# A change to a kernel

A Trainium2 kernel in raw Bass. Each change is traced through the code before it is run; then its result is given, and at the end why.

## The inputs

From the reference program:

~~~python
D_MODEL = 1024
BATCH = 1
SEQ = 512
DEPTH = 1
HEAD_DIM = 64
NA_HEADS = 8
NA_WIDTH = NA_HEADS * HEAD_DIM
NA_ROWS = 8
NA_COLS = 16
GRID_W = 64
DIL_PAIRS = ((128, 1), (512, 4), (2048, 16))
NB_GROUPS = len(DIL_PAIRS)
NB_HEADS_PER_GROUP = 4
NB_HEADS = NB_GROUPS * NB_HEADS_PER_GROUP
NB_WIDTH = NB_HEADS * HEAD_DIM
ALIBI_MAX_EXP = 8.0
LOCAL_QBLOCK = 64
D_FF = 2816
N_IN = 3 * NA_WIDTH + 3 * NB_WIDTH + 2 * D_MODEL
NORM_EPS = 1e-6
ATTN_SCALE = HEAD_DIM ** -0.5
DEPTH_2 = 2
PLE_DIM = 256
ROPE_THETA = 10000.0
EPS = 1e-6
NEG_INF = -1e30
A_HEADS = 8
A_KV_GROUPS = 2
A_CMP_LEN = 32
A_CMP_STRIDE = 16
A_CMP_HIDDEN = 256
A_SEL_LEN = 64
A_TOPK = 16
A_WINDOW = 512
A_Q_CHUNK = 128
A_FORCE_BONUS = 1e4
B_HEADS = 8
B_KV_HEADS = 2
B_WINDOW = 128
B_BLOCK = 128
C_HEADS = 8
C_Q_RANK = 256
C_KV_RANK = 256
C_NOPE = 64
C_ROPE = 32
C_V = 64
C_Q_BLOCK = 128
D_FF_2 = int(math.ceil(8 * D_MODEL / 3 / 256)) * 256
A_Q = A_HEADS * HEAD_DIM
A_KV = A_KV_GROUPS * HEAD_DIM
def setup_inputs(seed=0):
    out = dict(first_inputs(seed))
    for name, value in second_inputs(seed + 1).items():
        if name != "x":
            out[name + "_2"] = value
    return out
def setup_inputs(seed=0):
    import zlib
    import numpy as np
    out = dict(_drawn_inputs(seed))
    spreads = {}
    factors = {'ffn2_post_g': 3.46,
     'mix_norm_2': 4.234,
     'a_cmp_pos_k_2': 8.0,
     'b_sinks_2': 8.0,
     'c_q_norm_2': 8.0,
     'c_kv_norm_2': 8.0,
     'ple_norm_2': 7.033}
    for name, (base, spread) in spreads.items():
        noise = np.random.default_rng([zlib.crc32(name.encode()), seed]).standard_normal(out[name].shape)
        drawn = base * np.exp(spread * noise) if base else spread * noise
        out[name] = jnp.asarray(drawn.astype(out[name].dtype))
    for name, factor in factors.items():
        out[name] = (out[name] * factor).astype(out[name].dtype)
    return out
~~~

## The kernel

This version passes the check below. Parts that the changes do not touch are left out, as marked.

~~~python
from contextlib import ExitStack
import numpy as np
import concourse.bass as bass
from concourse import mybir
F32 = mybir.dt.float32
F32R = mybir.dt.float32r
I32 = mybir.dt.int32
ALU = mybir.AluOpType
ACT = mybir.ActivationFunctionType
AX = mybir.AxisListType.X
T = 512
DM = 1024
KC = 8
FF = 2816
FC = 22
EPS = 1e-6
NEG = -1e30
BIG = 3e38
BASE = 16512
K = 1024
# ... lines 21 to 35 left out
NRAW, NSPL, NMISC, NSWAP = 3, 4, 12, 4
# ... lines 37 to 39 left out
    def then_inc(self, *a):
        return self
    def wait_ge(self, *a):
        return self
    def matmul(self, *a, **k):
        return self
# ... lines 46 to 53 left out
    def tensor_tensor(self, *a, **k):
        return self
    def tensor_scalar(self, *a, **k):
        return self
# ... lines 58 to 76 left out
    def wait_ge(self, *events):
        for ev in events:
            if ev is None or (self.dry and not isinstance(ev, list)):
                continue
            if isinstance(ev, list):
                self.wait_ge(*ev)
                continue
            for sem, v in self.at[ev]:
                if v > self.met.get(sem, 0):
                    self.met[sem] = v
                    self.eng.wait_ge(self.sems[sem], v)
    def then_inc(self, ins, sem, *events):
        self.count[sem] += 1
        for ev in events:
            self.at[ev] = [(sem, self.count[sem])]
        return ins.then_inc(self.sems[sem], 1)
# ... lines 93 to 95 left out
    def __init__(self, bufs, oldest=False):
        self.bufs = bufs
        self.given = [0] * len(bufs) if oldest else None
        self.gives = 0
        self.free = [[] for _ in bufs]
        self.n = 0
        self.out = set()
    def take(self):
        while self.n % len(self.bufs) in self.out:
            assert len(self.out) < len(self.bufs)
            self.n += 1
        if self.given:
            self.n = min((k for k in range(len(self.bufs)) if k not in self.out), key=lambda k: self.given[k])
        i = self.n % len(self.bufs)
        self.n += 1
        self.out.add(i)
        return i, self.bufs[i], self.free[i]
    def give(self, i, *events):
        self.free[i] = list(events)
        self.gives += 1
        if self.given:
            self.given[i] = self.gives
        self.out.remove(i)
class Plan:
# ... lines 120 to 135 left out
        self.split_to = -1
# ... lines 137 to 140 left out
    def step(self, kind, **k):
        k["kind"], k["n"] = kind, len(self.steps)
        self.steps.append(k)
        return k["n"]
# ... lines 145 to 149 left out
    def landing(self, sem):
        self.landed[sem] = self.landed.get(sem, 0) + 16
        ev = ("land", sem, self.landed[sem])
        self.at[ev] = [(sem, self.landed[sem])]
        return ev
# ... lines 155 to 157 left out
        before = ("land", sem, self.landed[sem]) if sem in self.landed else None
# ... lines 159 to 173 left out
        self.xT = t([128, KC, T], 0)
# ... lines 175 to 180 left out
        self.gn = t([128, len(GAINS), KC], o)
        self.gcn = t([128, 8], o + 416)
        self.gh = t([128, 2, KC], o + 448)
        self.ones = t([128, 128], o + 512)
        self.acc = t([128, T], o + 1024)
        self.rstd = t([128, T], o + 3 * K)
        self.st = t([128, 256], o + 5 * K)
        self.tmp = Ring([t([128, T], o + (6 + 2 * i + 2 * (i > 5)) * K) for i in range(7)])
        assert o + 22 * K + BASE <= 229368
        self.Sr = Ring([t([128, T], RA + (78 + 2 * i) * K) for i in range(5)] + [t([128, T], o + 18 * K)])
        banks = [self.nc.alloc_psum_tensor(f"bk{i}", [128, T], F32) for i in range(8)]
        self.PB = Ring(banks[0:4])
        self.OB = Ring(banks[4:8], oldest=True)
        self.half = self.st[:, 240:248]
        self.vt = self.st[:, 232:240]
        self.nv = self.st[:, 248:256]
        self.acc_free = None
        self.acc_tok = None
        self.last_square = None
        self.v_free = None
        self.v_tok = None
        self.rf_tok = None
        self.nv_tok = None
        self.oT_free = None
    def unit(self, name, m, c0, n, ahead=2):
        u = len(self.units)
        self.units.append((name, m, c0, n))
        self.split_to = max(self.split_to, u + ahead)
        return u, self.spl[u % NSPL][:, 0, 0:n], self.spl[u % NSPL][:, 1, 0:n]
    def stream(self, ahead, on=("act", "dve")):
        u = len(self.units) - 1
        self.step("stream", load_to=u + ahead + 2, split_to=u + ahead, on=on)
    def dense(self, parts, xs, M=128, ring=None):
        b, bank, bt = (ring or self.PB).take()
# ... lines 215 to 221 left out
    def abreast(self, names, xs, cut=1):
# ... lines 223 to 249 left out
    def square_in(self, src, first, *t, on="pool"):
        if first:
            n = self.step("square", src=src, q=None, f=self.acc_free, t=list(t))
            return (n, "a"), (n, "a")
        i, q, f = self.tmp.take()
        n = self.step("square", src=src, q=q, f=f, t=list(t), acc_t=self.acc_tok, on=on)
        if on == "sums":
            self.last_square = (i, q, (n, "a"))
            return self.acc_tok, (n, "a")
        self.tmp.give(i, (n, "p"))
        return (n, "p"), (n, "a")
    def rms(self, width, tok, dst, free, n=4, squares=(), summed=None):
        got, held = [], []
        summed = [] if summed is None else summed
        def first():
            b, bank, bt = self.PB.take()
            late, self.last_square = (None if squares else self.last_square), None
            s = self.step("var", bank=bank, bt=bt, tok=tok, cols=n, width=width, v_free=self.v_free,
                          accs=squares or [[self.acc]], late=late and late[1:])
            if late:
                self.tmp.give(late[0], (s, "pe"))
            summed.append((s, "pe"))
            if not squares:
                self.acc_free = (s, "pe")
            held.append((b, bank, (s, "d")))
            self.sums_bank = held[-1]
            self.v_tok = (s, "p")
        def second(nv=0, dst=dst, at=0):
            b, bank, bt = held.pop() if held else self.PB.take()
            s = self.step("rstd", bank=bank, bt=bt, dst=dst, free=free, v=self.v_tok, nv=nv, at=at, behind=None)
            self.v_free = [(s, "pe"), (s, "nv")] if nv else (s, "pe")
            self.PB.give(b, (s, "a"))
            got.append((s, "a"))
            return s, bank
        return first, second, got
# ... lines 285 to 290 left out
        first, second, got = self.rms(DM, self.acc_tok, self.rstd[:], self.vec_now(), n=n)
# ... lines 292 to 319 left out
    def embed(self, l, m0, ps_at, w_at, free, raw_at=None):
        ps = self.tile([128, 2, 2, T], ps_at, F32R)
        ws = self.tile([128, 2, 2, 2, 256], w_at, F32R)
        raw, ready, sums = [], [], {}
# ... lines 324 to 346 left out
            n = self.step("dense", bank=bank[:], bt=bt, parts=[(None, tiles)], load_to=-1, split_to=-1)
# ... lines 348 to 357 left out
    def postnorm(self, gain, ft, xt, gi, product, store, n=4):
        first, second, got = self.rms(DM, self.acc_tok, self.rstd[:], self.vec_now())
        self.stream(4, on=("act",))
# ... lines 361 to 363 left out
        self.stream(4, on=("dve",))
# ... lines 365 to 393 left out
        free = self.now()
# ... lines 395 to 540 left out
    def gates(self, name, ms, H, sooner=()):
# ... lines 542 to 560 left out
            n = self.step("dense", bank=bank[:], bt=bt, parts=[(u, tiles[2 * k:2 * k + 2])], load_to=u + 4, split_to=u + 2,
                          first=k == 0, last=k == 3)
# ... lines 563 to 590 left out
        for half in (0, 1):
# ... lines 592 to 612 left out
    def project(self, name, m, xs, dst, free, view=lambda a: a, M=128):
        return self.evacuate(self.PB, *self.dense([(name, m, 0, list(range(8)))], xs, M), dst, free, view=view, M=M)
    def evacuate(self, ring, b, bank, tok, dst, free, view=lambda a: a, M=128):
# ... lines 616 to 625 left out
    def tokens_first(self, name, ncol, per, xs, dst, free, toks_of=None, nk=8, by=None):
# ... lines 627 to 629 left out
        for k0 in range(0, nk, per):
            u, wh, wl = self.unit(name, 0, k0 * ncol, per * ncol)
            ws = []
            for j in range(per):
                xh, xl, xt = xs(k0 + j)
# ... lines 635 to 643 left out
    def go(self):
        D, tile, RA = self.D, self.tile, self.RA
        tmp, PB, OB, st = self.tmp, self.PB, self.OB, self.st
# ... lines 647 to 650 left out
        xt = [self.landing(f"x{c}") for c in range(KC)]
# ... lines 652 to 654 left out
        self.one_tok, self.half_tok, self.gh_tok = ("one", "half", "gh")
        b, bank, _ = OB.take()
# ... lines 657 to 659 left out
        for c in range(KC):
            ht.append(self.gained(0, c, xt[c]))
            if c in START:
# ... lines 663 to 669 stand in the diff
        post, ft = self.add_post(free)
        fetch, halves, product, store = self.embed(0, 0, 40 * K, 32 * K, free)
        self.down("f1_d", FC, xs, post, early=True, at=((2, fetch), (4, halves)))
        xt, ht = self.postnorm(lambda c: self.gh[:, 0, c:c + 1], ft, xt, 2, product, store)
        H = self.hs(ht)
        fr = self.now()
# ... lines 676 to 708 left out
        for h in range(8):
            for qt in range(4):
# ... lines 711 to 715 left out
                def done(t, es, h=h, qt=qt):
# ... lines 717 to 722 left out
                na_us.append(dict(
                    half=h % 2, most=2, w=256, q=lambda h=h, qt=qt, p0=p0: qa[p0:p0 + 64, h // 2, qt * 128:(qt + 1) * 128],
# ... lines 725 to 727 left out
                    scale=0.125, nm=nm(qt * 8 + h), sm=sm(qt * 8 + h), open=opn, done=done,
# ... lines 729 to 736 left out
        fr = self.now()
# ... lines 738 to 748 left out
        for g in range(3):
# ... lines 750 to 769 left out
            for t, hh in order:
# ... lines 771 to 793 left out
                us.append(dict(
                    half=hh % 2, most=4, w=(b - a) * 128,
# ... lines 796 to 800 left out
                    vt=lambda v_t=v_t: v_t, o=lambda t=t, hh=hh, obk=obk: head_out(obk[t][1], hh),
                    sms=dil_cols(S_SM, t, hh), rss=dil_cols(S_RS, t, hh), ot=lambda t=t, obk=obk: obk[t][2]))
            back = [lambda: there.extend(self.gate_back("ga", m) for m in range(2))]
# ... lines 804 to 808 left out
        def sums(n=n):
# ... lines 810 to 812 left out
        fr = self.now()
# ... lines 814 to 831 left out
        free = self.now()
# ... lines 833 to 835 left out
        xt, ht = self.postnorm(lambda c: self.gn[:, 3, c:c + 1], ft, xt, 4, product, store)
        xs = self.ffn("f2", ht, wide=2)
        free = self.now()
        post, ft = self.add_post(free)
        fetch, halves, product, store = self.embed(1, 0, 40 * K, 32 * K, free)
        self.down("f2_d", FC, xs, post, early=True, at=((2, fetch), (4, halves)))
# ... lines 842 to 866 stand in the diff
        rp = self.st[:, 0:63]
        z = (self.step("zero", dst=rp, t=self.now()), "d")
        z = self.load(rp[:, 16:47], D["rpb"], z)
# ... lines 870 to 872 left out
    def rope_tables(self):
# ... lines 874 to 884 left out
        done = []
# ... lines 886 to 903 left out
    def merge(self, mg, fr, branches, group, hooks=None, view=None, there=()):
        toks = [None] * KC
        back = Ring([self.tile([128, T], self.RA + (80 + 2 * i) * K) for i in range(4)])
        back.free = [[fr] for _ in range(4)]
        order = [(m0, n, m) for m0 in range(0, KC, group) for n in range(len(branches)) for m in range(m0, m0 + group)]
        got = []
        def fetch(j):
            if j < len(order):
                _, n, m = order[j]
# ... lines 913 to 944 left out
    def rope(self, bank, b, tok, parts, cs, sn, tr, free, normed=False, then=None, later=False, done=None, rows=(0, 128)):
# ... lines 946 to 955 left out
        before = ("land", sem, self.landed[sem]) if sem in self.landed else None
        r0, r1 = rows
        pairs = [(slice(r0, r1, 2), slice(r0 + 1, r1, 2)), (slice(r0 + 1, r1, 2), slice(r0, r1, 2))]
        for _ in pairs:
# ... lines 960 to 976 left out
    def layer(self, L, xt, ht):
        D, tile, RA = self.D, self.tile, self.RA
        tmp, PB, OB, st = self.tmp, self.PB, self.OB, self.st
        nm, sm, columns, cn = self.nm, self.sm, self.columns, self.cn
        H = self.hs(ht)
        fr = self.now()
        s_ = str(L)
# ... lines 984 to 1026 left out
        def roped(name, m, dst, fr=fr, then=None):
            b, bank, tok = self.dense([(name, m, 0, list(range(8)))], H)
            res = []
            def fn():
                if not rr_t:
                    turned_tables()
                parts = dst if then is not None else [(dst, 0, 128)]
# ... lines 1034 to 1067 left out
        def heads_in(m, later=False, between=None):
            width = 256 if m % 2 else 384
            u, wh, wl = self.unit("cup" + s_, m, 0, 2 * width)
            res = []
            for n, x in ((1, 1), (0, 0), (0, 2))[:width // 128]:
                b, bank, bt = PB.take()
                tiles = []
                for c in range(2):
# ... lines 1076 to 1082 stand in the diff
            def turning():
                places = to_place[m // 2] = []
                def rotated(d):
                    for f in places:
                        f(d)
                    places[:] = [d]
                b, bank, tok = res[2]
                self.rope(bank, b, tok, [(pe[m // 2], 0, 128)], rt_[:, 2, :], rt_[:, 3, :], r_t[2:4], [fr, idle], later=later,
                          done=rotated)
            got = []
            for R, (b, bank, tok) in ((kf, res[0]), (qf, res[1])):
                took = [R[j].take() for j in range(2)]
                w = []
                if later and R is qf:
                    k = self.step("rows", dst=[took[j][1][64 * j:64 * j + 64, :] for j in range(2)],
                                  src=[bank[64 * j:64 * j + 64, :] for j in range(2)],
                                  t=[tok, took[0][2], took[1][2], fr, idle])
                    w = [(k, "d")] * 2
                for j in range(2 - len(w)):
                    k = self.step("copied", dst=took[j][1][64 * j:64 * j + 64, :], src=bank[64 * j:64 * j + 64, :],
                                  t=[tok, took[j][2], fr, idle])
# ... lines 1104 to 1109 stand in the diff
            qt2 = []
            def place(d):
                rows = ((32, 64), (0, 96))[m % 2]
                k = self.step("rows", dst=[tq[1 - j][1][32 + 32 * j:64 + 32 * j, :] for j in range(2)],
                              src=[pe[m // 2][rows[j]:rows[j] + 32, :] for j in range(2)],
# ... lines 1115 to 1132 left out
        for h, qt in [(hp + 4 * j, qt) for hp in range(4) for qt in (0, 2, 1, 3) for j in range(2)]:
# ... lines 1134 to 1143 left out
            def done(t, es, h=h, qt=qt):
# ... lines 1145 to 1160 left out
        fr = self.now()
# ... lines 1162 to 1173 left out
        for qt in range(4):
            for h in range(8):
# ... lines 1176 to 1180 left out
                def done(tok, es, qt=qt, h=h):
# ... lines 1182 to 1190 left out
                us.append(dict(
                    half=h // 4, most=4 if qt == 0 else 2, w=(qt + 1 - a) * 128,
# ... lines 1193 to 1198 left out
                    vt=lambda: v_t, o=lambda qt=qt, h=h: half_out(obk[qt][1], h), extra=extra,
                    sms=columns(S_SM, qt * 8 + h, 1), rss=columns(S_RS, qt * 8 + h, 1), ot=lambda qt=qt: obk[qt][2]))
        k2 = [tile([128, 2, 2, 560], RA + int(o_ * K), F32R) for o_ in (32, 52)]
        w2 = tile([128, 2, 192], RA + 41 * K)
# ... lines 1203 to 1205 left out
        def keys(kv, fr):
# ... lines 1207 to 1214 left out
                kt2[kv].extend(w_)
                return w_[0] + w_[1]
            if kv == 0:
# ... lines 1218 to 1223 stand in the diff
                tmp.give(i, *put(r_, d))
            for g in range(2):
                for p0, sh in ((0, 0), (64, 1)):
# ... lines 1227 to 1231 left out
        fr = self.now()
# ... lines 1233 to 1238 left out
        def squeeze(kv, half):
# ... lines 1240 to 1242 left out
            for j4 in (2 * half, 2 * half + 1):
                u, wh, wl = self.unit("cw1" + s_, kv, j4 * 1024, 1024)
                ws = []
                for jj in range(4):
                    j = j4 * 4 + jj
                    xh, xl = (k2[kv][:, p, :, :].rearrange("p g t -> p (g t)")[:, 2 * j:2 * j + 1089:16] for p in range(2))
# ... lines 1249 to 1256 left out
            def flip():
                i2, yy, f2 = tmp.take()
                b2, bank2, bt2 = OB.take()
                k = self.step("gelu", t=(c, "a"), bank=bank2, bt=bt2,
                              hb=st[:, 160 + 2 * kv:162 + 2 * kv], x=xx, y=yy, f2=f2,
                              h=hids[kv][:].rearrange("p c g n -> p c (g n)")[:, :, 0:69], free=fr)
                OB.give(b2, (k, "b", 1))
                tmp.give(i, (k, "d"))
                tmp.give(i2, (k, "d"))
                hid_t.append((k, "d"))
# ... lines 1267 to 1284 left out
        b, bank, bt = OB.take()
# ... lines 1286 to 1291 left out
        def crossing(hs, last):
            return self.step("cmp_cross", banks=[g[1] for g in got], bts=[g[2] for g in got], qq=qq, qt_=list(qt_), kcm=kcm,
                             kc_t=kc_t, dst=cross, hs=hs, last=last)
        crossing((2, 3, 0), False)
# ... lines 1296 to 1305 stand in the diff
        sg = tile([128, 4, 24], RA + 45 * K)
        sgs = tile([128, 4, 24], RA + 55 * K)
        n = self.step("gates", sg=sg, sgs=sgs, src=va[:, :, 384:408], t=[fr2, v_t])
# ... lines 1309 to 1314 left out
        for qt in range(4):
            for kind in range(2):
                for h in range(8):
# ... lines 1318 to 1352 left out
                    def later(qt=qt, kind=kind, h=h, f_=cmp_scores):
# ... lines 1354 to 1357 left out
                    def done(tok, es, qt=qt, kind=kind, h=h):
# ... lines 1359 to 1382 left out
        fr = self.now()
# ... lines 1384 to 1400 left out
        post, xt, ht = residual(7 + 3 * L, xt)
# ... lines 1402 to 1404 left out
        post, xt, ht = residual(8 + 3 * L, xt)
        self.down("f3" + s_ + "_d", FC, xs, post)
        self.factor()
        H = self.hs(ht)
        fr = self.now()
        if L == 0:
            fetch, halves, product, store = self.embed(1, 4, RA, RA + 8 * K, fr, raw_at=RA + 16 * K)
        new, back, due, ht = [], {}, [], []
        if L == 1:
            self.goal, self.goal_t = tile([128, KC, T], RA), []
        def squares():
            for f in due:
                f()
            due.clear()
# ... lines 1419 to 1422 left out
        def gate(m, bg, gb, tg):
            i, s, f = tmp.take()
            io, o, to = back[m]
            k = self.step("gated", g=gb, tg=tg, o=o, to=to, s=s, f=f, r=self.rf_tok, sum=None)
            PB.give(bg, (k, "g"))
            tmp.give(io, (k, "o"))
            n = self.step("ple", m=m, s=s, t=[(k, "o"), xt[m]])
# ... lines 1430 to 1436 stand in the diff
                                  scale=self.gn[:, 12, m:m + 1])
                    self.goal_t.append((k, "a"))
# ... lines 1439 to 1446 stand in the diff
            if L == 0 and m == 5:
                halves()
            squares()
            if L == 0 and m == KC - 1:
                for j in range(4):
                    product(j)
                ht = [self.gained(9, c, list(new[c]), tg) for c in range(3)]
            if self.factor_due:
                self.late.append(lambda a=(m, bg, gb, tg): gate(*a))
# ... lines 1456 to 1464 stand in the diff
            xt = [[a, b] for a, b in zip(xt, ht)]
            for j in range(4):
                store(j)
            self.factor()
        return xt, ht
# ... lines 1470 to 1487 left out
    src = bank[0:4, 0:256].rearrange("p (k c) -> p k c", k=2)
# ... lines 1489 to 1491 left out
def tensor(e, P):
    pe = e.eng
    def three(o, wh, wl, xh, xl, start, stop):
        pe.matmul(o, wh, xh, start=start, stop=False)
        pe.matmul(o, wh, xl, start=False, stop=False)
        return pe.matmul(o, wl, xh, start=False, stop=stop)
    for s in P.steps:
        kind, n = s["kind"], s["n"]
        if kind == "here":
            e.here((n, "pe"))
        elif kind == "idle_products":
            e.wait_ge(P.one_tok)
            for _ in range(12):
                pe.matmul(s["bank"], P.ones[:], P.ones[:], start=True, stop=True)
        elif kind == "dense":
            e.wait_ge(s["bt"])
            for i, (u, tiles) in enumerate(s["parts"]):
                if u is not None:
                    e.wait_ge(("hi", u), ("lo", u))
                for j, (wh, wl, xh, xl, xt) in enumerate(tiles):
                    e.wait_ge(xt)
                    end = j == len(tiles) - 1
                    last = end and s.get("last", True)
                    ins = three(s["bank"], wh, wl, xh, xl, i == 0 and j == 0 and s.get("first", True),
# ... lines 1516 to 1521 stand in the diff
                u, *planes = s["us"][k][c // per]
                xh, xl, xt = s["xs"][c]
                e.wait_ge(("hi", u), ("lo", u), xt, s["bts"][k])
                wh, wl = (w[:, c % per * 128:(c % per + 1) * 128] for w in planes)
                ins = three(s["banks"][k][:], wh, wl, xh, xl, c == 0, c == KC - 1)
                if c == KC - 1:
                    e.then_inc(ins, "sums", ("used", u), (n, "pe", k))
                elif c % per == per - 1:
                    e.then_inc(ins, "sums", ("used", u))
        elif kind == "tokens":
            u = s["u"]
            e.wait_ge(("hi", u), ("lo", u))
            for i, w in enumerate(s["ws"]):
                e.wait_ge(w["xt"])
                first, last = w["k"] == 0, w["k"] == s["nk"] - 1
                for t in range(4):
                    e.wait_ge(s["bts"][t])
# ... lines 1539 to 1542 left out
                    if t == 3 and i == len(s["ws"]) - 1:
                        e.then_inc(ins, "sums", ("used", u), (n, "pe", t))
                    elif last:
                        e.then_inc(ins, "sums", (n, "pe", t))
        elif kind == "var":
            e.wait_ge(s["bt"], s["tok"], P.one_tok)
# ... lines 1549 to 1560 left out
            e.then_inc(ins, "stats", (n, "pe"))
        elif kind == "flip":
            e.wait_ge(*s["bts"], P.c_tok)
# ... lines 1564 to 1641 left out
        elif kind == "cmp_v":
# ... lines 1643 to 1646 left out
            e.then_inc(ins, "stats", (n, "pe"))
        elif kind == "cmp_cross":
            e.wait_ge(*s["bts"], s["kc_t"])
# ... lines 1650 to 1672 left out
        elif kind == "cmp_value":
            e.wait_ge(s["bt"], s["t"], s["vc_t"])
# ... lines 1675 to 1679 left out
def scalar(e, P):
    act = e.eng
    def halves(s):
        while e.parted <= min(s["split_to"], len(P.units) - 1):
# ... lines 1684 to 1688 left out
            e.then_inc(act.copy(P.spl[u % NSPL][:, 0, 0:n], P.raw[u % NRAW][:, 0:n]), "halves", ("hi", u))
            e.parted += 1
    for s in P.steps:
# ... lines 1692 to 1698 stand in the diff
                halves(s)
        elif kind == "tokens":
            halves(s)
# ... lines 1702 to 1710 left out
        elif kind == "gain":
            e.wait_ge(s["t"], P.g_tok)
            gi, c = s["gi"], s["c"]
            e.then_inc(act.activation(P.hT[:, 0, c, :], P.xT[:, c, :], ACT.Copy, scale=P.gn[:, gi, c:c + 1]), "acts", (n, "a"))
# ... lines 1715 to 1724 left out
        elif kind == "swiglu":
            for w in s["ws"]:
                e.wait_ge((n, "g", w["j"]), w["fe"])
                e.then_inc(act.activation(w["e"][:], w["s"][:], ACT.Tanh, scale=0.5), "acts", (n, "t", w["j"]))
            for w in s["ws"]:
                e.wait_ge((n, "p", w["j"]), s["free"])
                e.then_inc(act.copy(w["hi"], w["s"][:]), "acts", (n, "a", w["j"]))
        elif kind == "split":
            e.wait_ge(s["t"])
            e.then_inc(act.copy(s["hi"], s["src"]), "acts", (n, "a"))
        elif kind == "score":
            for j, b in enumerate(s["bs"]):
                for i, w in enumerate(b["ws"]):
                    S = b["S"][:, w["at"]:w["at"] + w["w"]]
                    e.wait_ge((n, "m", j, i))
                    e.then_inc(act.activation(S, S, ACT.Exp, bias=w["nm"], scale=-1.0, accum_out=w["sm"]), "exps", (n, "e", j, i))
# ... lines 1741 to 1777 left out
        elif kind == "copied":
            e.wait_ge(s["t"])
            e.then_inc(act.activation(s["dst"], s["src"], ACT.Square if s.get("square") else ACT.Copy, scale=s.get("scale", 1.0)),
                       "acts", (n, "a"))
        elif kind == "leave":
            e.wait_ge(s["v"], s["done"], s["f"])
            e.then_inc(act.activation(s["rows"][:, 0, :], s["banks"][0][:], ACT.Copy, scale=P.vt[:, s["t"]:s["t"] + 1]),
                       "acts", (n, 0))
        elif kind == "gelu":
            e.wait_ge((n, "y"))
            y = s["y"][:, 0:140].rearrange("p (c n) -> p c n", c=2)[:, :, 0:69]
            e.then_inc(act.activation(y, y, ACT.Tanh, scale=0.7978845608028654), "acts", (n, "t"))
        elif kind == "cmp_cross":
            if s["last"]:
                e.wait_ge((n, "pe", 0))
                e.then_inc(act.copy(s["dst"][:, 0, :], s["banks"][0][:]), "acts", (n, "a"))
# ... lines 1794 to 1801 left out
        elif kind == "gates":
            e.wait_ge(s["t"])
            e.then_inc(act.activation(s["sg"][:], s["src"], ACT.Tanh, scale=0.5), "acts", (n, "a"))
# ... lines 1805 to 1808 left out
def vector(e, P):
    dve = e.eng
    def rests(s):
        while e.parted <= min(s["split_to"], len(P.units) - 1):
            u = e.parted
            n = P.units[u][3]
            e.wait_ge(("hi", u))
            hi, lo = (P.spl[u % NSPL][:, p, 0:n] for p in range(2))
            e.then_inc(dve.tensor_tensor(lo, P.raw[u % NRAW][:, 0:n], hi.bitcast(F32), ALU.subtract), "rests", ("lo", u))
            e.parted += 1
    def vec(ins, *events):
        return e.then_inc(ins, "vecs", *events)
    for s in P.steps:
        kind, n = s["kind"], s["n"]
        if kind == "here":
            e.here((n, "dve"))
        elif kind == "begin":
            vec(dve.memset(P.ones[:], 1.0), P.one_tok)
            vec(dve.memset(P.half, -0.5), P.half_tok)
# ... lines 1828 to 1834 stand in the diff
                rests(s)
        elif kind == "square":
            if s["q"] is not None and s["on"] == "dve":
                e.wait_ge((n, "a"), s["acc_t"])
                vec(dve.tensor_tensor(P.acc[:], P.acc[:], s["q"][:], ALU.add), (n, "p"))
        elif kind == "gain":
            gi, c = s["gi"], s["c"]
            e.wait_ge((n, "a"), s["t"], s["low"], P.g_tok)
            vec(dve.scalar_tensor_tensor(P.hT[:, 1, c, :], P.xT[:, c, :], P.gn[:, gi, c:c + 1], P.hT[:, 0, c, :].bitcast(F32),
                                         ALU.mult, ALU.subtract), (n, "d"))
        elif kind == "var":
# ... lines 1846 to 1851 stand in the diff
                vec(dve.tensor_copy(P.nv[:, 0:s["nv"]], P.vt[:, 0:s["nv"]]), (n, "nv"))
        elif kind == "by_rstd":
            e.wait_ge(s["r"], s["t"])
            vec(dve.tensor_tensor(s["dst"], s["src"], s.get("rs", P.rstd[0:s["dst"].shape[0], :]), ALU.mult), (n, "d"))
# ... lines 1856 to 1862 left out
        elif kind == "swiglu":
            for w in s["ws"]:
                e.wait_ge(w["tg"], w["f"], s["r"])
# ... lines 1866 to 1877 left out
                vec(dve.tensor_tensor(w["lo"], w["s"][:], w["hi"].bitcast(F32), ALU.subtract), (n, "d", w["j"]))
        elif kind == "split":
            e.wait_ge((n, "a"), s["t"])
            vec(dve.tensor_tensor(s["lo"], s["src"], s["hi"].bitcast(F32), ALU.subtract), (n, "d"))
        elif kind == "score":
            for j, b in enumerate(s["bs"]):
                e.wait_ge((n, "pe", j), b["f"])
                for i, w in enumerate(b["ws"]):
                    c, k = w["at"], w["w"]
                    e.wait_ge(w["tt"])
                    e.then_inc(dve.tensor_tensor_reduce(b["S"][:, c:c + k], b["bank"][:, c:c + k], w["table"], -w["scale"],
# ... lines 1889 to 1920 left out
        elif kind in ("zero", "ones"):
# ... lines 1922 to 1951 left out
        elif kind == "weigh":
            for r in range(4):
                s4, o4 = (a[:, :, r * 128:(r + 1) * 128] for a in (s["s"], s["o"]))
                e.wait_ge((n, "pe", r), s["f"], s["ot"])
                vec(dve.tensor_tensor(s4, s["banks"][r][:, 0:384].rearrange("p (c l) -> p c l", c=3), o4, ALU.mult), (n, "d", r))
# ... lines 1957 to 1963 stand in the diff
            e.wait_ge(s["tg"], s["r"], s["f"])
            vec(dve.tensor_tensor(s["s"][:], s["g"][:], P.rstd[:], ALU.mult), (n, "g"))
        elif kind == "opened":
            x = s["s"]
            e.wait_ge(s["t"], s["to"], s["f"])
# ... lines 1969 to 1975 left out
                vec(dve.tensor_tensor(s["sum"][:], s["sum"][:], x[:], ALU.add), (n, "d"))
        elif kind == "merged":
            e.wait_ge((n, "a"), s["t"])
            vec(dve.scalar_tensor_tensor(s["lo"], s["s"][:], 0.5, s["hi"].bitcast(F32), ALU.mult, ALU.subtract), (n, "d"))
# ... lines 1980 to 2005 left out
            vec(dve.tensor_scalar(s["dst"][:], y[:], -3.1415925, None, ALU.max), (n, "d"))
# ... lines 2007 to 2043 left out
                vec(dve.tensor_scalar(x[:, ch, :], s["bank"][:, ch * 70:ch * 70 + 69], s["hb"][:, ch:ch + 1], None, ALU.add),
                    (n, "b", ch))
# ... lines 2046 to 2058 left out
                vec(dve.tensor_copy(s["dst"][:, 1, :], s["banks"][1][:]), (n, "d"))
# ... lines 2060 to 2076 left out
            vec(dve.scalar_tensor_tensor(S3, s["bank"][:, 0:256].rearrange("p (h n) -> p h n", h=8), 0.125, mk,
                                         ALU.mult, ALU.add), (n, "b"))
# ... lines 2079 to 2096 left out
            e.wait_ge((n, "pe"), s["f"])
            vec(dve.tensor_copy(s["PT"][:, 0:256], s["bank"][:, 0:256]), (n, "d"))
        elif kind == "plus":
            x = P.xT[:, s["m"], :]
# ... lines 2101 to 2107 stand in the diff
            e.wait_ge(s["v"], s["done"], s["f"])
            vec(dve.tensor_scalar(s["rows"][:, 1, :], s["banks"][1][:], P.vt[:, s["t"]:s["t"] + 1], None, ALU.mult), (n, 1))
def gpsimd(e, P):
    pool = e.eng
    for s in P.steps:
        kind, n = s["kind"], s["n"]
# ... lines 2114 to 2117 left out
            pool.dma_start(s["dst"], s["src"]).then_inc(e.sems[s["sem"]], 16)
        elif kind == "square":
            if s["q"] is not None and s["on"] == "pool":
                e.wait_ge((n, "a"), s["acc_t"])
                e.then_inc(pool.tensor_tensor(P.acc[:], P.acc[:], s["q"][:], ALU.add), "pools", (n, "p"))
        elif kind == "var":
# ... lines 2124 to 2129 stand in the diff
        elif kind == "scale_table":
            e.wait_ge(s["t"], s["r"])
            e.then_inc(pool.tensor_tensor(s["x"], s["x"], P.rstd[:], ALU.mult), "pools", (n, "p"))
        elif kind == "rope":
            e.wait_ge(s["t"])
            e.then_inc(pool.tensor_tensor(s["sw"][:], s["sw"][:], s["sn"], ALU.mult), "pools", (n, "s"))
def sync(e, P):
    sp = e.eng
    def weights(to):
        while e.loaded <= min(to, len(P.units) - 1):
            i = e.loaded
            name, m, c0, n = P.units[i]
            if i >= NRAW:
                e.wait_ge(("hi", i - NRAW), ("lo", i - NRAW))
            sp.dma_start(P.raw[i % NRAW][:, 0:n], P.D[name][m, :, c0:c0 + n]).then_inc(e.sems[f"w{i % NRAW}"], 16)
            e.loaded += 1
    for s in P.steps:
        kind, n = s["kind"], s["n"]
        if kind == "begin":
            sp.dma_start(P.gn[:], P.D["gains"]).then_inc(e.sems["g"], 16)
            for c in range(KC):
                sp.dma_start(P.xT[:, c, :], P.D["xT"][:, c, :]).then_inc(e.sems[f"x{c}"], 16)
# ... lines 2152 to 2158 left out
        elif kind == "swap":
            e.wait_ge(s["t"])
            for to, of in s["pairs"]:
                sp.dma_start(s["sw"][to, :], s["y"][of, :]).then_inc(e.sems[s["sem"]], 16)
        elif kind == "leave":
            for h in range(2):
                e.wait_ge((n, h))
                sp.dma_start(P.out[s["t"], :, h * T:(h + 1) * T], s["rows"][:, h, :]).then_inc(e.sems[f"o{2 * s['t'] + h}"], 16)
        elif kind == "end":
            e.wait_ge([("land", sem, v) for sem, v in P.landed.items() if sem[0] in "omh"])
def build(nc, D, out):
# ... lines 2170 to 2176 left out
    P = Plan(nc, D, out)
    for u in range(len(P.units)):
        P.at["raw", u] = [(f"w{u % NRAW}", 16 * (u // NRAW + 1))]
    with ExitStack() as ctx:
        names = [n for group in SIGNALS.values() for n in group] + LANDINGS
        sems = {n: ctx.enter_context(nc.semaphore("s_" + n)) for n in names}
# ... lines 2183 to 2186 left out
        def _(eng):
# ... lines 2188 to 2200 left out
def _fm(w, cols=None):
# ... lines 2202 to 2261 left out
    I = {k: np.asarray(v) for k, v in inputs.items()}
# ... lines 2263 to 2321 left out
    w2 = []
# ... lines 2323 to 2338 left out
~~~

## The check

Each version is built for the chip and then run in the instruction-level simulator with its race detector on. The run must end, and the outputs must be finite and agree with the reference within bounds. A version can fail by a data race, a semaphore race, a deadlock, NaN or inf, wrong values, a read of memory that it has not written, or a refusal by the build. The simulator fills memory that was never written with NaN and refuses most reads of bytes that still belong to an earlier tile.

## Change 1, to the kernel above

~~~diff
--- before.py
+++ after.py
@@ -663,7 +663,7 @@
                 self.step("stream", load_to=-1, split_to=START[c], on=("act", "dve"))
         def sums():
             for c in range(KC):
-                self.acc_tok, r = self.square_in(self.xT[:, c, :], c == 0, xt[c], on="dve")
+                self.acc_tok, r = self.square_in(self.xT[:, c, :], c == 0, xt[c], on="dve" if c < KC - 1 else "sums")
             self.factor()
         xs = self.ffn("f1", ht, hook=self.rope_tables(), wide=1, cut=2, then=sums)
         free = self.now()
@@ -842,25 +842,33 @@
         xt, ht = self.postnorm(lambda c: self.gh[:, 1, c:c + 1], ft, xt, 6, product, store)
         for L in range(2):
             xt, ht = self.layer(L, xt, ht)
-        first, _, _ = self.rms(DM, self.acc_tok, None, None)
+        last = self.last
         lower = [OB.take() for t in range(4)]
-        upper = [PB.take() for t in range(3)]
-        bts = [g[2] for g in lower + upper]
-        def flip(bts, todo):
-            n = self.step("flip", bts=bts, todo=[(bank[:, (m % 4) * 128:(m % 4) * 128 + 128],
-                                                  self.goal[:, m, t * 128:(t + 1) * 128], self.goal_t[m]) for m, t, bank in todo])
-            return (n, "pe")
-        flip(bts, [(m, t, lower[t][1]) for m in range(4) for t in range(4)]
-             + [(m, t, upper[t][1]) for m in range(4, 7) for t in range(3)])
-        first()
-        _, bank, bt = self.sums_bank
-        done = [flip([], [(7, t, upper[t][1]) for t in range(3)]), flip([bt], [(m, 3, bank) for m in range(4, 8)])]
+        upper = [PB.take() for t in range(2)]
+        ups = [upper[0][1], upper[1][1], *last["banks"]]
+        def summed(h, b, bt):
+            return self.step("sum_half", h=h, bank=b, bt=bt, tok=last["acc"], q=last["q"], t=last["sq"][h], v_free=self.v_free)
+        def flip(h, bts):
+            out = []
+            for t in (2 * h, 2 * h + 1):
+                n = self.step("flip", bts=bts, todo=[((lower[t][1] if m < 4 else ups[t])[:, (m % 4) * 128:(m % 4) * 128 + 128],
+                                                      self.goal[:, m, t * 128:(t + 1) * 128],
+                                                      self.goal_t[m if m < KC - 1 else m + h]) for m in range(KC)])
+                out.append((n, "pe"))
+            return out
+        v0 = summed(0, ups[2], last["free"][0])
+        done = flip(0, [lower[0][2], lower[1][2], upper[0][2], upper[1][2]])
         rows = tile([128, 4, 2, T], RA + 16 * K)
-        banks = [[lower[t][1], upper[t][1] if t < 3 else bank] for t in range(4)]
-        for t in range(4):
-            self.step("leave", t=t, rows=rows[:, t], banks=banks[t], v=self.v_tok, done=done[t // 3], f=self.goal_free)
-            for h in range(2):
-                self.landing(f"o{2 * t + h}")
+        def leave(t, v):
+            self.step("leave", t=t, rows=rows[:, t], banks=[lower[t][1], ups[t]], v=(v, "p"), done=done[t], f=self.goal_free)
+            for j in range(2):
+                self.landing(f"o{2 * t + j}")
+        leave(0, v0)
+        v1 = summed(1, ups[3], last["free"][1])
+        done += flip(1, [lower[2][2], lower[3][2], (v0, "d"), (v1, "d")])
+        leave(1, v0)
+        leave(2, v1)
+        leave(3, v1)
         self.step("end")
     def bias_tables(self):
         D = self.D
@@ -1076,7 +1084,7 @@
                     xh, xl, xt_ = CX(n)(c)
                     a_ = width * c + 128 * x
                     tiles.append((wh[:, a_:a_ + 128], wl[:, a_:a_ + 128], xh, xl, xt_))
-                k = self.step("dense", bank=bank[:], bt=bt, parts=[(u, tiles)], load_to=u + 4, split_to=u + 2)
+                k = self.step("dense", bank=bank[:], bt=bt, parts=[(u, tiles)], load_to=u + 4, split_to=u if later else u + 2)
                 res.append((b, bank, (k, "pe")))
                 if between is not None and n == 1:
                     between()
@@ -1104,6 +1112,8 @@
                     w.append((k, "a"))
                 PB.give(b, *w)
                 got.append((took, w))
+            if later:
+                self.stream(2)
             if m % 2 == 0:
                 turning()
             tq = got[1][0]
@@ -1218,6 +1228,7 @@
                 kt2[kv].append(roped("kc" + s_, 0, lambda r: [(r, 0, 128)], fr=fr, then=put))
             else:
                 b, bank, tok = self.dense([("kc" + s_, 1, 0, list(range(8)))], H)
+                self.stream(3)
                 i, r_, f = tmp.take()
                 d = self.times_rstd(r_[:], bank[:], [tok, f])
                 PB.give(b, d)
@@ -1296,10 +1307,10 @@
         n = crossing((1,), True)
         cross_t = [(n, "a"), (n, "d")]
         for g in range(2):
-            b, bank, bt = OB.take()
+            b, bank, bt = PB.take()
             n = self.step("cmp_v", g=g, bank=bank, bt=bt, hr=hr, w2=w2, t=[d, w2_t], bd=bd, bd_t=bd_t)
             vc_t = (n, "a")
-            OB.give(b, vc_t)
+            PB.give(b, vc_t)
         tmp.give(i3, (n, "pe"))
         for g in range(2):
             OB.give(got[g][0], cross_t[g])
@@ -1430,7 +1441,7 @@
             tmp.give(i, (n, "d"))
             new.append([(n, "d")])
             def square():
-                self.acc_tok, r = self.square_in(self.xT[:, m, :], m == 0, (n, "d"), on="pool" if m < KC - 1 else "sums" if L == 1 else "dve")
+                self.acc_tok, r = self.square_in(self.xT[:, m, :], m == 0, (n, "d"), on="pool" if m < KC - 1 else "dve")
                 new[m].append(r)
                 if L == 1:
                     k = self.step("copied", dst=self.goal[:, m, :], src=self.xT[:, m, :], t=[(n, "d"), fr],
@@ -1439,8 +1450,36 @@
             due.append(square)
         bring(0)
         bring(1)
+        def last_by_halves():
+            m = KC - 1
+            two = [PB.take() for h in range(2)]
+            u, wh, wl = self.unit("plg" + s_, m, 0, K)
+            k = self.step("dense_halves", banks=[g[1] for g in two], bts=[g[2] for g in two], u=u, load_to=u, split_to=u,
+                          tiles=[(wh[:, c * 128:(c + 1) * 128], wl[:, c * 128:(c + 1) * 128], *H(c)) for c in range(KC)])
+            squares()
+            i, s, f = tmp.take()
+            iq, q, fq = tmp.take()
+            io, o, to = back[m]
+            last = dict(banks=[g[1] for g in two], q=q, acc=self.acc_tok, free=[], sq=[])
+            for h in range(2):
+                cols = slice(256 * h, 256 * h + 256)
+                g = self.step("gated", g=two[h][1][:, 0:256], tg=(k, "pe", h), o=o[:, cols], to=to, s=s[:, cols], f=f, r=self.rf_tok,
+                              sum=None, cols=cols)
+                n = self.step("ple", m=m, s=s[:, cols], t=[(g, "o"), xt[m]], cols=cols)
+                w = self.step("square", src=self.xT[:, m, cols], q=q[:, cols], f=fq, t=[(n, "d")], acc_t=None, on="sums")
+                w2 = self.step("copied", dst=self.goal[:, m, cols], src=self.xT[:, m, cols], t=[(n, "d"), fr],
+                               scale=self.gn[:, 12, m:m + 1])
+                PB.give(two[h][0], (g, "g"))
+                last["free"].append((g, "g"))
+                last["sq"].append((w, "a"))
+                self.goal_t.append((w2, "a"))
+            self.last = last
+            self.goal_free = fr
         for m in range(KC):
             bring(m + 2)
+            if L == 1 and m == KC - 1:
+                last_by_halves()
+                return None, None
             bg, gb, tg = self.dense([("plg" + s_, m, 0, list(range(8)))], H)
             if L == 0 and m == 3:
                 fetch()
@@ -1456,9 +1495,6 @@
             else:
                 gate(m, bg, gb, tg)
         xt = new
-        if L == 1:
-            squares()
-            self.goal_free = fr
         if L == 0:
             ht += [self.gained(9, c, list(xt[c]), tg) for c in range(3, KC)]
             squares()
@@ -1516,6 +1552,23 @@
                                 last and i == len(s["parts"]) - 1)
                     if last:
                         e.then_inc(ins, "sums", ("used", u), (n, "pe"))
+        elif kind == "dense_halves":
+            u = s["u"]
+            e.wait_ge(("hi", u), ("lo", u))
+            for h in range(2):
+                e.wait_ge(s["bts"][h])
+                for j, (wh, wl, xh, xl, xt) in enumerate(s["tiles"]):
+                    e.wait_ge(xt)
+                    ins = three(s["banks"][h][:, 0:256], wh, wl, xh[:, 256 * h:256 * h + 256], xl[:, 256 * h:256 * h + 256],
+                                j == 0, j == KC - 1)
+                e.then_inc(ins, "sums", (n, "pe", h))
+        elif kind == "sum_half":
+            e.wait_ge(s["bt"], s["tok"], s["t"], P.one_tok)
+            for a in (P.acc, s["q"]):
+                for c in (2 * s["h"], 2 * s["h"] + 1):
+                    ins = pe.matmul(s["bank"][:, c:c + 1], a[:, c * 128:(c + 1) * 128], P.ones[:, 0:1],
+                                    start=a is P.acc and c == 2 * s["h"], stop=a is not P.acc, skip_group_check=True)
+            e.then_inc(ins, "stats", (n, "pe"))
         elif kind == "abreast":
             for c, k in s["order"]:
                 per = KC // len(s["us"][k])
@@ -1692,7 +1745,7 @@
         kind, n = s["kind"], s["n"]
         if kind == "here":
             e.here((n, "act"))
-        elif kind in ("dense", "abreast", "squeeze"):
+        elif kind in ("dense", "dense_halves", "abreast", "squeeze"):
             halves(s)
         elif kind == "stream":
             if "act" in s["on"]:
@@ -1828,7 +1881,7 @@
             e.wait_ge(P.g_tok)
             for i, j in ((0, 1), (1, 5)):
                 vec(dve.tensor_scalar(P.gh[:, i, :], P.gn[:, j, :], 0.5, None, ALU.mult), P.gh_tok)
-        elif kind in ("dense", "abreast", "squeeze", "tokens"):
+        elif kind in ("dense", "dense_halves", "abreast", "squeeze", "tokens"):
             rests(s)
         elif kind == "stream":
             if "dve" in s["on"]:
@@ -1846,6 +1899,10 @@
             k = s["cols"] * len(s["accs"])
             e.wait_ge((n, "pe"), s["v_free"])
             vec(dve.tensor_scalar(P.vt[:, 0:k], s["bank"][:, 0:k], 1.0 / s["width"], EPS, ALU.mult, ALU.add), (n, "d"))
+        elif kind == "sum_half":
+            c = 2 * s["h"]
+            e.wait_ge((n, "pe"), s["v_free"])
+            vec(dve.tensor_scalar(P.vt[:, c:c + 2], s["bank"][:, c:c + 2], 1.0 / DM, EPS, ALU.mult, ALU.add), (n, "d"))
         elif kind == "rstd":
             if s["nv"]:
                 e.wait_ge(s["v"])
@@ -1957,7 +2014,7 @@
         elif kind == "gated":
             x = s["s"]
             e.wait_ge(s["tg"], s["r"], s["f"])
-            vec(dve.tensor_tensor(x[:], s["g"][:], P.rstd[:], ALU.mult), (n, "g"))
+            vec(dve.tensor_tensor(x[:], s["g"][:], P.rstd[:, s.get("cols", slice(0, T))], ALU.mult), (n, "g"))
             e.wait_ge((n, "t"), s["to"])
             vec(dve.scalar_tensor_tensor(x[:], x[:], 1.0, s["o"][:], ALU.add, ALU.mult), (n, "o"))
         elif kind == "sigmoid":
@@ -2101,7 +2158,7 @@
             e.wait_ge(s["t"])
             vec(dve.tensor_tensor(x, x, s["bank"][:], ALU.add), (n, "d"))
         elif kind == "ple":
-            x = P.xT[:, s["m"], :]
+            x = P.xT[:, s["m"], s.get("cols", slice(0, T))]
             e.wait_ge(s["t"])
             vec(dve.scalar_tensor_tensor(x, s["s"][:], 0.5, x, ALU.mult, ALU.add), (n, "d"))
         elif kind == "leave":
@@ -2124,6 +2181,10 @@
             k = s["cols"] * len(s["accs"])
             e.wait_ge((n, "d"), P.half_tok)
             e.then_inc(pool.tensor_tensor(P.vt[:, 0:k], P.vt[:, 0:k], P.half[:, 0:k], ALU.pow), "pools", (n, "p"))
+        elif kind == "sum_half":
+            c = 2 * s["h"]
+            e.wait_ge((n, "d"), P.half_tok)
+            e.then_inc(pool.tensor_tensor(P.vt[:, c:c + 2], P.vt[:, c:c + 2], P.half[:, 0:2], ALU.pow), "pools", (n, "p"))
         elif kind == "both":
             e.wait_ge(s["t"])
             e.then_inc(pool.tensor_tensor(s["dst"], s["dst"], s["src"], ALU.add), "pools", (n, "p"))
~~~

### Trace

1. The hunks, in order.
- 663: the last first-norm square goes `on="sums"`; it holds a `tmp` slot until `rms.first` runs.
- 842: the tail is rewritten with `sum_half`, four `flip` steps and four `leave` steps; 4 OB banks, 2 PB banks taken, and the two `last["banks"]`.
- 1076, 1104, 1218: stream pacing (`split_to=u if later`, `stream(2)`, `stream(3)`); `spl`, `raw`.
- 1296: `cmp_v` takes its bank from PB instead of OB.
- 1430: the `"sums"` case in `square` is dropped.
- 1439: `last_by_halves` for L=1, m=7; two PB banks, two `tmp` slots, `goal_t[7]`, `goal_t[8]`.
- 1456: the L=1 ending moves into that function.
- 1516, 1692, 1828: `dense_halves` on three engines, `sum_half` on PE.
- 1846, 2124: `sum_half` on DVE and Pool, `P.vt` columns.
- 1957, 2101: `cols` on `gated` and `ple`.

2. Hunk 663. With c=7, `square_in` stores `last_square` and returns the old `acc_tok`. `rms.first` takes it as `late` when `squares` is empty and gives the slot back with `(s, "pe")`. The body of `factor` and the PE `var` lines are left out. The printed `late=late and late[1:]` hands over both the tile and its token, so the printed part is consistent.

3. Pacing. `halves` overwrites `spl[u % 4]` and needs unit u-4 to be used; that wait is in the left-out lines. After `self.dense` on unit u, `stream(3)` splits up to u+3, whose slot belonged to u-1, a unit whose step is already issued. It asks for loads to u+5; `weights` waits on `("hi", i - NRAW)`, at most u+2, which the dense step before it has split. `raw` for u+3 needs the halves of u, done at the dense step. No cycle forms. With `split_to=u` the unit in use is still split by its own step, and `stream(2)` restores the lead afterwards.

4. Hunk 1296. `PB.take()` returns the free events, they go in as `bt`, and the bank is given back with `vc_t`. Are PB banks all out here? The banks in `got` return through `OB.give`, so PB is not consumed by them. The ring carries the ordering.

5. The loop at L=1. m=6 runs dense, `squares()`, then `gate(6)` unless `factor_due` defers it; the handling of `self.late` is left out. `last_by_halves` calls `squares()`, which runs square(6) on `"pool"` and appends `goal_t[6]`. `acc=self.acc_tok` is read after that, so it names the add of chunk 6. The halves append indexes 7 and 8, matching `m + h` at m=7. No `("used", u)` event is raised for this unit; it is the last unit, so no split of u+4 asks for it.

6. Bank identities. `two` takes slots a, a+1 with `self.n` at a+2, and both are given back. Is `upper` the same pair? The next two takes give a+2 and a+3 mod 4, neither out since `gate(6)` returned its bank. So `ups` is four distinct banks. `upper`'s free events are the `(k, "g")` of m=5 and m=6, passed in the `bts` of `flip(0, ...)`.

7. Accesses to `ups[2]`: `dense_halves` h=0 writes columns 0:256; DVE reads after `(k, "pe", 0)`; `sum_half` 0 waits `bt=(g, "g")`, writes columns 0 and 1; DVE reads after `(n, "pe")`; the flip for t=2 waits `(v0, "d")`; DVE `leave` 2 waits `done[2]`. `ups[3]` follows the same chain with columns 2 and 3, `(v1, "d")` and `done[3]`. While DVE reads half 0, PE writes half 1 into another bank. In `leave`, ScalarE reads `lower[t]` and DVE reads `ups[t]`. Every cross-engine pair on a bank has a wait.

8. Flags in `sum_half`, h=0. Matmuls: (acc, c=0, start), (acc, c=1, no start), (q, 0), (q, 1). The Trainium skill, "PSUM — Partial Sum Buffer", states that a first matmul clears the written bits of the whole bank on the quadrants it writes, and that later groups on disjoint columns overwrite where the bit is clear. Output covers 128 partitions, so all quadrants clear. Column 1 is overwritten, then both columns add `q`. The matmuls run in program order on TensorE. `q[:, 0:256]` is written by square h=0, covered by `s["t"]`; h=1 reads `q[:, 256:512]` under its own token. The sums are complete.

9. Shapes and operands. `bank[:, c:c + 1]` is [128,1] from `a` [128,128] and `ones[:, 0:1]`, fp32. `three` gets [128,256] slices. Pool touches only SBUF (`vt`, `half[:, 0:2]`, memset to -0.5 at `begin`). `P.rstd[:, cols]` is [128,256], matching `g`. For `x[:]` on a sliced AP, the deciding fact is that slices compose to [128,256].

10. `P.vt`. DVE writes columns 0:2 after `v_free`; Pool raises them after `(n, "d")`; `leave` 0 and 1 wait `(v0, "p")`, `leave` 2 and 3 wait `(v1, "p")`. Does the h=1 write of columns 2:4 meet reads of column 0 or 1? The columns are disjoint, and earlier readers fall under `v_free`.

11. The halves on `s`, `xT`, `goal`. Each half has its own step number, so `(n, "g")`, `(n, "t")`, `(n, "o")` stay apart, on disjoint columns. The ScalarE `gated` and `square` lines are left out; they receive sliced `s`, `src`, `q`. `ple` waits `(g, "o")` and `xt[7]`; square and `copied` wait `(n, "d")`. Does the write of `xT[:, 7]` race the reads of `hT`? Those are different tiles. `s`, `q` and `back[7]` are never given back, and the tail takes no `tmp`.

12. Cycles in the tail. PE order: halves, sum 0, flips 0 and 1, sum 1, flips 2 and 3. DVE order: gated/ple twice, sum 0, leave 0, sum 1, leaves 1 to 3. DVE leave 0 needs flip 0, which needs only `goal_t[0..7]`. PE sum 1 needs `(g, "g")` and square h=1, both issued before any `leave`. Flip 2 needs `(v1, "d")`, which follows leave 0 and PE sum 1; neither depends on flip 2. The graph is acyclic. `done[t]` is a TensorE increment at the end of flip t, on lines left out. `landing` counts `o0` to `o7` once each, matching `f"o{2 * s['t'] + h}"`. `rows` and `f=self.goal_free` keep their old values.

13. Weighing. No step found a certain fault. The riskiest new access is the reuse of `last["banks"]` after they were given to PB: step 6 shows the ring does not hand them out again, and `done += flip(1, [lower[2][2], lower[3][2], (v0, "d"), (v1, "d")])` orders the transposes after the DVE reads. The forecast is a pass, with a residual risk in the left-out lines.

Verdict before the run: it passes the check (chance of passing: 80 in 100).

### Result

The version passed the check. It also gave the right result on a Trainium2 chip.

## Why change 1 passed

A near version failed with a data race:

~~~text
PsumBankConflict: PSUM bank conflict (core 0): DVE READ(bk3) and the earlier PE WRITE(bk3) both use PSUM bank 3, partitions 0-31, and nothing orders them: the earlier instruction is PE instruction #14036 and engine DVE is only synchronized with PE instructions through #14016.
Prior Instruction I-29922 :  PE Matmult out=[dt.float32@bk3_set+256:[[512, 128], [1, 256]]] in=[dt.float32r@t2_50_set+7424:[[8192, 128], [1, 256]], dt.float32r@t10_58_set+768:[[2048, 128], [1, 128]]] start_tensor_calc=False stop_tensor_calc=False tile_size=(128, 128) tile_position=(0, 0) 
[cut]
~~~

From that version to this one (the hunks that bear on the fault; 3 others are left out):

~~~diff
--- before.py
+++ after.py
@@ -1453,7 +1453,7 @@
         def last_by_halves():
             m = KC - 1
-            b, bank, bt = PB.take()
+            two = [PB.take() for h in range(2)]
             u, wh, wl = self.unit("plg" + s_, m, 0, K)
-            k = self.step("dense_halves", bank=bank, bt=bt, u=u, load_to=u, split_to=u,
+            k = self.step("dense_halves", banks=[g[1] for g in two], bts=[g[2] for g in two], u=u, load_to=u, split_to=u,
                           tiles=[(wh[:, c * 128:(c + 1) * 128], wl[:, c * 128:(c + 1) * 128], *H(c)) for c in range(KC)])
             squares()
@@ -1461,8 +1461,8 @@
             iq, q, fq = tmp.take()
             io, o, to = back[m]
-            last = dict(bank=b, q=q, acc=self.acc_tok, free=[], sq=[])
+            last = dict(banks=[g[1] for g in two], q=q, acc=self.acc_tok, free=[], sq=[])
             for h in range(2):
                 cols = slice(256 * h, 256 * h + 256)
-                g = self.step("gated", g=bank[:, cols], tg=(k, "pe", h), o=o[:, cols], to=to, s=s[:, cols], f=f, r=self.rf_tok,
+                g = self.step("gated", g=two[h][1][:, 0:256], tg=(k, "pe", h), o=o[:, cols], to=to, s=s[:, cols], f=f, r=self.rf_tok,
                               sum=None, cols=cols)
                 n = self.step("ple", m=m, s=s[:, cols], t=[(g, "o"), xt[m]], cols=cols)
@@ -1555,9 +1555,10 @@
         elif kind == "dense_halves":
             u = s["u"]
-            e.wait_ge(s["bt"], ("hi", u), ("lo", u))
+            e.wait_ge(("hi", u), ("lo", u))
             for h in range(2):
+                e.wait_ge(s["bts"][h])
                 for j, (wh, wl, xh, xl, xt) in enumerate(s["tiles"]):
                     e.wait_ge(xt)
-                    ins = three(s["bank"][:, 256 * h:256 * h + 256], wh, wl, xh[:, 256 * h:256 * h + 256], xl[:, 256 * h:256 * h + 256],
+                    ins = three(s["banks"][h][:, 0:256], wh, wl, xh[:, 256 * h:256 * h + 256], xl[:, 256 * h:256 * h + 256],
                                 j == 0, j == KC - 1)
                 e.then_inc(ins, "sums", (n, "pe", h))
~~~

The most fragile place is the last gate product, computed in two halves so that DVE reads half 0 while TensorE still writes half 1. Of this product's matmuls, the `gated` step of half 0 waits only on `tg=(k, "pe", h)`, which is raised after the first half's matmuls.

The rule comes from the Trainium skill, "PSUM — Partial Sum Buffer": two engines on one bank and quadrant collide even on disjoint columns, so PSUM is guarded by bank, not by address.

The near version took one bank, `b, bank, bt = PB.take()`, wrote `s["bank"][:, 256 * h:256 * h + 256]` and read `g=bank[:, cols]`. Its message names PE Matmult I-29922 with `out=[dt.float32@bk3_set+256:[[512, 128], [1, 256]]]`, columns 256 to 511, the shape of the h=1 write. It is unordered against a DVE read of bk3. The reader's line is cut, but the counts point to `gated` for h=0. The operand offsets 7424 = 4096 + 6 × 512 + 256 and 768 = 6 × 128 fit `xl` and `wh` of chunk 6, the 20th matmul of h=1. DVE is synchronized through #14016, 20 instructions before #14036, which is the end of h=0, where `(n, "pe", h)` is raised.

This version takes `two = [PB.take() for h in range(2)]`, writes `s["banks"][h][:, 0:256]` and reads `two[h][1][:, 0:256]`, so the overlapping accesses fall in different banks. Later reuse of those banks is ordered by `last["free"][h]` and by `(v0, "d"), (v1, "d")`. The near version on a chip: not run.

The trace in hindsight. The forecast was right. Step 7 decided it: "While DVE reads half 0, PE writes half 1 into another bank." Step 13 named the reuse of `last["banks"]` as the riskiest access, whereas the near version failed on the shared bank. Step 5 left open whether `gate(6)` is deferred, and step 6 assumed that it is not: "neither out since `gate(6)` returned its bank" rested on the left-out handling of `self.late`. Steps 2, 3, 4, 11 and 12 also rested on left-out lines, and step 9 guessed that slices compose. Step 12 is false in saying that flip 0 "needs only `goal_t[0..7]`": `e.wait_ge(*s["bts"], P.c_tok)` also makes it wait for the free events of its banks, which belong to earlier steps and close no cycle. The pass settles the deferred gate, the `late` square and the pacing for this run.

To carry over. When a matmul output is split into column halves so that a reader can start on the first half, check that each half has its own PSUM bank, or that the reader waits for the last write to that bank, or that the later write waits for the reader; with nothing to order them, disjoint columns of one bank and quadrant still collide.
